# A change to a kernel

A Trainium2 kernel in raw Bass. Each change is traced through the code before it is run; then its result is given, and at the end why.

## The inputs

From the reference program:

~~~python
D_MODEL = 1024
BATCH = 1
SEQ = 512
DEPTH = 2
DEC_BATCH = 8
DEC_SEQ = 1
PAST_LEN = 512
PAGE_SIZE = 128
N_SB_LAYERS = (DEPTH + 1) // 2
N_RET_LAYERS = DEPTH // 2
SB_HEADS = 8
SB_HEAD_DIM = 64
SB_WIDTH = SB_HEADS * SB_HEAD_DIM
QBLOCK = 128
SB_BIAS_INIT = -6.0
POOL_WINDOWS = (2, 4, 8, 16)
POOL_GROUP = 128
POOL_WIDTH = len(POOL_WINDOWS) * POOL_GROUP
POOL_BUF = max(POOL_WINDOWS) - 1
EVEN_IN = 3 * SB_WIDTH + POOL_WIDTH
EVEN_MIX = SB_WIDTH + POOL_WIDTH
RET_HEADS = 4
RET_QK_DIM = 256
RET_V_DIM = 512
RET_QK_WIDTH = RET_HEADS * RET_QK_DIM
RET_V_WIDTH = RET_HEADS * RET_V_DIM
ODD_IN = 2 * RET_QK_WIDTH + 2 * RET_V_WIDTH
RET_CHUNK = 128
ROPE_BASE = 10000.0
D_FF = 2816
N_SUB = 3
NORM_EPS = 1e-6
kernel_name = 'hybrid_stickbreak_pool_retention_step'
_drawn_inputs = setup_inputs
def setup_inputs(seed: int = 0) -> dict:
    key = jax.random.key(seed)
    ks = jax.random.split(key, 22)
    f32 = jnp.float32
    n_pages = PAST_LEN // PAGE_SIZE
    n_used = DEC_BATCH * n_pages
    n_phys = n_used + max(1, n_used // 4)
    nrm = lambda k, shape, s: jax.random.normal(k, shape, f32) * s
    page_table = jax.random.permutation(ks[8], n_phys)[:n_used].reshape(DEC_BATCH, n_pages).astype(jnp.int32)
    return {
        'x_prompt': nrm(ks[0], (BATCH, SEQ, D_MODEL), 1.0),
        'x_sample': nrm(ks[1], (DEC_BATCH, DEC_SEQ, D_MODEL), 1.0),
        'c_prompt': nrm(ks[2], (BATCH, D_MODEL), 1.0),
        'c_sample': nrm(ks[3], (DEC_BATCH, D_MODEL), 1.0),
        'cache_k': nrm(ks[4], (N_SB_LAYERS, n_phys, PAGE_SIZE, SB_HEADS, SB_HEAD_DIM), 1.0),
        'cache_v': nrm(ks[5], (N_SB_LAYERS, n_phys, PAGE_SIZE, SB_HEADS, SB_HEAD_DIM), 1.0),
        'state_pool': nrm(ks[6], (N_SB_LAYERS, DEC_BATCH, POOL_BUF, POOL_WIDTH), 1.0),
        'state_ret': nrm(ks[7], (N_RET_LAYERS, DEC_BATCH, RET_HEADS, RET_QK_DIM, RET_V_DIM), 0.5),
        'page_table': page_table,
        'w_ada': nrm(ks[9], (DEPTH, D_MODEL, N_SUB * 3 * D_MODEL), 0.5 * D_MODEL ** -0.5),
        'b_ada': nrm(ks[10], (DEPTH, N_SUB * 3 * D_MODEL), 0.01),
        'norm_pre': 1.0 + nrm(ks[11], (DEPTH, N_SUB, D_MODEL), 0.05),
        'norm_post': 1.0 + nrm(ks[12], (DEPTH, N_SUB, D_MODEL), 0.05),
        'ffn_w_in': nrm(ks[13], (DEPTH, 2, D_MODEL, 2 * D_FF), D_MODEL ** -0.5),
        'ffn_w_out': nrm(ks[14], (DEPTH, 2, D_FF, D_MODEL), D_FF ** -0.5),
        'w_in_even': nrm(ks[15], (N_SB_LAYERS, D_MODEL, EVEN_IN), D_MODEL ** -0.5),
        'sb_bias': SB_BIAS_INIT + nrm(ks[21], (N_SB_LAYERS, SB_HEADS), 0.1),
        'pool_w': nrm(ks[16], (N_SB_LAYERS, len(POOL_WINDOWS), POOL_GROUP, POOL_GROUP), POOL_GROUP ** -0.5),
        'pool_scale': 1.0 + nrm(ks[17], (N_SB_LAYERS, POOL_WIDTH), 0.1),
        'w_out_even': nrm(ks[18], (N_SB_LAYERS, EVEN_MIX, D_MODEL), EVEN_MIX ** -0.5),
        'w_in_odd': nrm(ks[19], (N_RET_LAYERS, D_MODEL, ODD_IN), D_MODEL ** -0.5),
        'w_out_odd': nrm(ks[20], (N_RET_LAYERS, RET_V_WIDTH, D_MODEL), RET_V_WIDTH ** -0.5),
    }
def setup_inputs(seed=0):
    import zlib
    import numpy as np
    out = dict(_drawn_inputs(seed))
    spreads = {}
    factors = {'sb_bias': 8.0}
    for name, (base, spread) in spreads.items():
        noise = np.random.default_rng([zlib.crc32(name.encode()), seed]).standard_normal(out[name].shape)
        drawn = base * np.exp(spread * noise) if base else spread * noise
        out[name] = __import__('jax').numpy.asarray(drawn.astype(out[name].dtype))
    for name, factor in factors.items():
        out[name] = (out[name] * factor).astype(out[name].dtype)
    return out
~~~

## The kernel

This version passes the check below. Parts that the changes do not touch are left out, as marked.

~~~python
from contextlib import ExitStack
import concourse.bass as bass
from concourse import mybir
F32 = mybir.dt.float32
F32R = mybir.dt.float32r
I32 = mybir.dt.int32
ACT = mybir.ActivationFunctionType
ALU = mybir.AluOpType
AX = mybir.AxisListType
P = 128
DM = 1024
SEQ = 512
NS = 8
KC = DM // P
HP = SEQ // 2
HS = NS // 2
HT = HP + HS
FF = 2816
FC = FF // P
NB = 1 + NS
HEADS = 8
HD = 64
PAST = 512
PAGES = PAST // P
PHYS = 40
WINDOWS = (2, 4, 8, 16)
BUF = 15
RH = 4
RV = 512
VT = RV // P
EPS = 1e-6
W8 = 8 * P
W11 = 11 * P
PLAN = [("in0", 2 * FC, W8), ("out0", 16, W11), ("evin", 16, W8), ("evout", 8, W8),
        ("in1", 2 * FC, W8), ("out1", 16, W11), ("in2", 2 * FC, W8), ("out2", 16, W11),
        ("odin", 48, W8), ("odout", 16, W8), ("in3", 2 * FC, W8), ("out3", 16, W11)]
BASE, WIDTH = {}, []
# ... lines 38 to 40 left out
UNITS = len(WIDTH)
SUB = {"out0": 0, "evout": 1, "out1": 2, "out2": 3, "odout": 4, "out3": 5}
CHUNKS = 2 * 9 * KC
INPUTS = ["in0", "evin", "in1", "in2", "odin", "in3"]
CG = 32
GROUPS = CHUNKS // KC
def ada_slots(b):
    g = 3 * b + 2
    turn = [("turn", g)]
    if b == 5:
        return [turn]
    part = [[("block", 8 * g + 8 * n + k) for k in range(KC)] for n in (1, 2)]
    if INPUTS[b] == "evin":
        part = [[[c] for c in p[:6]] + [p[6:]] for p in part]
    else:
        part = [[[c] for c in p] for p in part]
    return [turn] + part[0] + [[("turn", g + 1)]] + part[1] + [[("turn", g + 2)]]
ADA = {n: ada_slots(b) for b, n in enumerate(INPUTS)}
def ada_at(name, i):
    return ADA[name][i] if i < len(ADA[name]) else []
def ada_loads(name, i):
    c0 = 24 * INPUTS.index(name) + 24
    end = c0 + 16 if name != "in3" else c0
    def reach(n):
        done = [c for step in ADA[name][:n] for what, c in step if what == "block"]
        return min(end, (done[-1] if done else c0 - 1) + 3)
    return range(reach(i - 1) if i else c0 + 1, reach(i))
def width(u):
    return WIDTH[u] if u < UNITS else 0
def decoder_step(nc, x_t, c_t, k_pages, v_pages, pool_past, ret_past, table, w_ada, b_ada, g_pre, g_post,
                 w_in, w_out, w_even, w_evout, w_odd, w_odout, bias_b, pool_w, pool_s, rope_c, rope_s, decay,
                 gammas, pool_r, y_t, k_t, v_t, pool_p, pool_n, ret_p, ret_n):
    with ExitStack() as ctx:
        def sem(name):
            return ctx.enter_context(nc.semaphore(name))
        top = [nc.sbuf_base + (-nc.sbuf_base) % 64]
        def at(name, shape, offset, dt=F32):
            return nc.alloc_sbuf_tensor_at(name, [P] + shape, dt, offset=offset)
        def size(shape):
            n = 4
            for d in shape:
                n *= d
            return n
        def sb(name, shape, dt=F32):
            t = at(name, shape, top[0], dt)
            top[0] += (size(shape) + 63) // 64 * 64
            return t
        X = sb("X", [KC, 2, HT])
        HH = sb("HH", [KC, 2, HT], F32R)
        low_at = top[0]
        HL = sb("HL", [KC, 2, HT], F32R)
        Y = at("Y", [KC, 2, HT], low_at)
        hi_at = low_at - size([KC, 2, HT])
        G_at = top[0]
        GH = sb("GH", [FC, 2, HT], F32R)
        GL = sb("GL", [FC, 2, HT], F32R)
        G_end = top[0]
        AFIRST = at("AFIRST", [16, W8], G_at)
        RAW = sb("RAW", [2, W11])
        WH = sb("WH", [2, W11], F32R)
        ads_at = top[0] + size([W8])
        WL = sb("WL", [2, W11], F32R)
        ADS = at("ADS", [2 * P], ads_at)
        AW = sb("AW", [2, W8])
        MOD = sb("MOD", [CHUNKS, NB])
        CS = at("CS", [KC, NB], G_at + size([16, W8]))
        CSP = sb("CSP", [KC, CG])
        SA1 = sb("SA1", [CHUNKS])
        SA2 = sb("SA2", [CHUNKS])
        ONES = sb("ONES", [P])
        ACC = sb("ACC", [2, HT])
        sq_at = top[0]
        SQ = sb("SQ", [2, 2, HT])
        sg_at = top[0]
        SG = sb("SG", [2, 2, HT])
        VAR = sb("VAR", [2, HT])
        RS = sb("RS", [2, HT])
        ns_at = top[0]
        NT = sb("NT", [2, HT])
        IDENT = sb("IDENT", [P])
        SR = sb("SR", [2, RV])
        assert top[0] <= nc.sbuf_usable_end, (top[0], nc.sbuf_usable_end)
        GAIN = at("GAIN", [96], ns_at)
        G32 = SQ
        g = G_at
        VF = at("VF", [4, SEQ], g)
        OH = at("OH", [KC, 2, HT], g, F32R)
        OL = at("OL", [KC, 2, HT], g + size([KC, 2, HT]), F32R)
        g += 2 * size([KC, 2, HT])
        QP = at("QP", [4, SEQ], g); g += size([4, SEQ])
        KP = at("KP", [4, SEQ], g); g += size([4, SEQ])
        VP = at("VP", [4, SEQ], g); g += size([4, SEQ])
        KV = at("KV", [2, PAGES, 4 * P], g); g += size([2, PAGES, 4 * P])
        QKVS = at("QKVS", [12, NS], g); g += size([12, NS])
        QB = at("QB", [4, NS, 2], g); g += size([4, NS, 2])
        BIAS = at("BIAS", [PAGES * NS * HEADS], g); g += size([256])
        TRI = at("TRI", [P], g); g += size([P])
        UP = at("UP", [4, 16 + SEQ], g); g += size([4, 16 + SEQ])
        US = at("US", [4, NS, 16], g); g += size([4, NS, 16])
        PWT = at("PWT", [4, P], g); g += size([4, P])
        RCP = at("RCP", [4, 16], g); g += size([4, 16])
        UD = at("UD", [4, NS], g); g += size([4, NS])
        OS = at("OS", [4, NS], g); g += size([4, NS])
        PSC = at("PSC", [4], g); g += 64
        PT = at("PT", [NS * PAGES], g, I32); g += size([32])
        assert g <= G_end, (g, G_end)
        LEN = [SEQ - P * j for j in range(4)]
        OFF = [sum(LEN[:j]) for j in range(4)]
        CAUSAL = sum(LEN)
        a = hi_at
        ZS = at("ZS", [2, CAUSAL], a); a += size([2, CAUSAL])
        SP = at("SP", [2, CAUSAL], a); a += size([2, CAUSAL])
        ZN = at("ZN", [3, 256], a); a += size([3, 256])
        OF = at("OF", [2, 2, HT], a); a += size([2, 2, HT])
        assert a <= G_at
        UA = at("UA", [4, 16 + SEQ], hi_at)
        UB = at("UB", [4, 16 + SEQ], hi_at + size([4, 16 + SEQ]))
        g = G_at
        O32 = at("O32", [16, 2, HT], g)
        OGL = at("OGL", [16, 2, HT], g, F32R)
        g += size([16, 2, HT])
        OGH = at("OGH", [16, 2, HT], g, F32R)
        QR = at("QR", [2, SEQ], g); g += size([2, SEQ])
        KR = at("KR", [2, SEQ], g); g += size([2, SEQ])
        QRS = at("QRS", [2, NS], g); g += size([2, NS])
        KRS = at("KRS", [2, NS], g); g += size([2, NS])
        PRD = at("PRD", [2, NS], g); g += size([2, NS])
        QKS = at("QKS", [3, NS], g); g += 128
        VSF = at("VSF", [4, NS], g); g += size([4, NS])
        VQ = at("VQ", [4, NS], g); g += size([4, NS])
        XS = at("XS", [2, 4, NS], g); g += size([2, 4, NS])
        KDEC = at("KDEC", [RH, 4], g); g += 64
        VR = at("VR", [4, RV], g); g += size([4, RV])
        KT = at("KT", [4, 2 * P], g); g += size([4, 2 * P])
        SGO = at("SGO", [4, 2, HT], g); g += size([4, 2, HT])
        OO = at("OO", [4, 2, HT], g)
        VFO = at("VFO", [4, 2, HT], g); g += size([4, 2, HT])
        SC = at("SC", [CAUSAL], g)
        RP = at("RP", [2, RV], g); g += size([CAUSAL])
        DEC = at("DEC", [SEQ], g); g += size([SEQ])
        COS = at("COS", [2, HT], g); g += size([2, HT])
        SIN = at("SIN", [2, HT], g); g += size([2, HT])
        TR = at("TR", [3, 2, HT], g); g += size([3, 2, HT])
        assert g <= G_end, (g, G_end)
        SEL = at("SEL", [NS, P], sq_at)
        VS = at("VS", [RV], ns_at)
        SR2 = at("SR2", [2, RV], sg_at)
        STATE = [SR[:, 0, :], SR[:, 1, :], SR2[:, 0, :], SR2[:, 1, :]]
        PS = [ctx.enter_context(nc.psum_tensor(f"PS{i}", [P, 2, 512], F32)) for i in range(4)]
        ST = PS[2]
        ADAP = PS[3]
# ... lines 192 to 201 left out
        gate_evac = sem("gate_evac"); up_evac = sem("up_evac"); gh_done = sem("gh_done"); gl_done = sem("gl_done")
# ... lines 203 to 207 left out
        h_ready = sem("h_ready")
# ... lines 209 to 223 left out
        EV = BASE["evin"]
        def even_sp(sp, load_unit, load_norm_chunks):
            load_unit("evin", 0, 0)
            load_unit("evin", 0, 1)
            load_norm_chunks(1)
            sp.wait_ge(h_ready, KC + 1)
            for dst, src in ((PWT[:], pool_w), (RCP[:], pool_r), (PSC[:], pool_s), (BIAS[:], bias_b),
                             (US[:, :, :, 0:BUF], pool_past), (PT[0:1, :], table)):
                sp.dma_start(dst, src).then_inc(ev_in, 16)
            for i in range(2, 16):
                load_unit("evin", i - i % 2, i % 2)
            for i in range(8):
                load_unit("evout", i - i % 2, i % 2)
        def even_pe(pe, products, ada_step):
            def scores_past(b):
                pe.wait_ge(qb_ready, 1)
                pe.wait_ge(kv_in[b % 2], 64 * (b // 2 + 1))
                for p in range(PAGES):
                    for t in range(4):
                        c = p * 64 + b * HEADS + 2 * t
                        last = nc.tensor.matmul(PS[2][:, 0, c:c + 2], KV[:, b % 2, p, t * P:(t + 1) * P],
                                                QB[:, t, b, :], start=True, stop=True)
                last.then_inc(kv_used, 1)
            def values_past(b):
                n = NS + b
                pe.wait_ge(kv_in[n % 2], 64 * (n // 2 + 1))
                for t in range(4):
                    for p in range(PAGES):
                        c = p * 64 + b * HEADS + 2 * t
                        last = nc.tensor.matmul(PS[3][:, 1, 64 + b * 8 + 2 * t:66 + b * 8 + 2 * t],
                                                KV[:, n % 2, p, t * P:(t + 1) * P], ZN[:, 2, c:c + 2],
                                                start=(p == 0), stop=(p == PAGES - 1))
                last.then_inc(kv_used, 1)
            for i in range(16):
                pe.wait_ge(lo_done, EV + i + 3)
                if i >= 2:
                    pe.wait_ge(ev_dve, i - 1)
                products(i % 2, i % 2, HH, HL, 0, KC, True, True, (h_ready, KC) if i == 0 else None)
                ada_step("evin", i)
                if 6 <= i < 14:
                    scores_past(i - 6)
            ada_step("evin", 16)
            pe.wait_ge(ident_ok, 3)
            pe.wait_ge(ev_act, 16)
            pe.wait_ge(ev_dve, 16)
            for i in range(4):
                for t in range(4):
                    last = nc.tensor.transpose(PS[i // 2][:, i % 2, t * P:(t + 1) * P],
                                               VF[:, t, i * P:(i + 1) * P], IDENT[:])
                last.then_inc(vt_done, 1)
            pe.wait_ge(zn_dve, 2)
            nc.tensor.matmul(PS[3][:, 0, 64:320], TRI[:], ZN[:, 1, :], start=True, stop=False)
            for p in range(1, PAGES):
                for q in range(p):
                    last = nc.tensor.matmul(PS[3][:, 0, 64 + 64 * q:128 + 64 * q], ONES[:],
                                            ZN[:, 1, 64 * p:64 * p + 64], start=False,
                                            stop=(p == PAGES - 1 and q == p - 1))
            last.then_inc(zn_sum, 1)
            pe.wait_ge(d_ready, 1)
# ... lines 283 to 285 left out
            for g in range(4):
                pe.wait_ge(vp_ready, g + 1)
                src = (UA, UB)[g % 2]
                nc.tensor.matmul(PS[g // 2][:, g % 2, 0:SEQ], PWT[:, g, :], src[:, g, 16:16 + SEQ],
                                 start=True, stop=True).then_inc(pool_mm, 1)
            def scores(h):
                t, r = h // 2, HD * (h % 2)
                for j in range(4):
                    n = 4 * h + j
                    if n >= 2:
                        pe.wait_ge(z_dve, n - 1)
                    nc.tensor.matmul(PS[0][:, j % 2, 0:LEN[j]], KP[r:r + HD, t, j * P:(j + 1) * P],
                                     QP[r:r + HD, t, j * P:SEQ], start=True, stop=True).then_inc(z_done, 1)
            pe.wait_ge(pool_evac, 4)
            scores(0)
# ... lines 301 to 329 left out
            for n in range(8):
                pe.wait_ge(lo_done, u0 + n + 3)
                pe.wait_ge(y_act, KC + n + 1)
                pe.wait_ge(y_dve, KC + n + 1)
                products(n % 2, n % 2, OH, OL, 0, KC, True, True)
        def halves(ap):
            return ap.rearrange("p (a b) -> p a b", a=2)
        def even_act(act, split_hi, evac_y, load_blocks):
            for i in range(16):
                u = EV + i + 2
                split_hi(u - u % 2, u % 2, width(u))
                act.wait_ge(unit_done, EV + i + 1)
                load_blocks("evin", i)
                dst = ((QP, KP, VF)[i // 4][:, i % 4, :] if i < 12 else UP[:, i % 4, 16:16 + SEQ])
# ... lines 344 to 350 left out
            def split_of(m, dst, cols):
                nc.scalar.activation(OH[:, dst, :, 0:cols], OF[:, m % 2, :, 0:cols], ACT.Copy).then_inc(oh_ready, 1)
# ... lines 353 to 364 left out
            def softplus(h):
                act.wait_ge(z_dve, 4 * h + 4)
                if h >= 2:
                    act.wait_ge(o_done, h - 1)
                nc.scalar.activation(SP[:, h % 2, :], ZS[:, h % 2, :], ACT.Abs).then_inc(z_act, 1)
                act.wait_ge(z_act, h + 1)
                nc.scalar.activation(SP[:, h % 2, :], SP[:, h % 2, :], ACT.Exp, scale=-1.0).then_inc(e_done, 1)
                act.wait_ge(e_done, h + 1)
                nc.scalar.activation(SP[:, h % 2, :], SP[:, h % 2, :], ACT.Ln, bias=ONES[:, 0:1]).then_inc(l_done, 1)
# ... lines 374 to 454 left out
            def split_ol(m, seq, dst, cols):
                dve.wait_ge(oh_ready, seq + 1)
                nc.vector.tensor_tensor(OL[:, dst, :, 0:cols], OF[:, m % 2, :, 0:cols],
                                        OH[:, dst, :, 0:cols].bitcast(F32), ALU.subtract).then_inc(ol_ready, 1)
            for g in range(4):
                split_ol(g, g, 4 + g, HT)
            def softplus(h):
                for j in range(4):
                    dve.wait_ge(z_done, 4 * h + j + 1)
                    nc.vector.tensor_scalar(ZS[:, h % 2, OFF[j]:OFF[j] + LEN[j]], PS[0][:, j % 2, 0:LEN[j]],
                                            HD ** -0.5, BIAS[:, h:h + 1], ALU.mult, ALU.add).then_inc(z_dve, 1)
                dve.wait_ge(l_done, h + 1)
                dve.wait_ge(z_dve, 4 * h + 4)
                nc.vector.scalar_tensor_tensor(SP[:, h % 2, :], ZS[:, h % 2, :], 0.0, SP[:, h % 2, :], ALU.max,
                                               ALU.add).then_inc(sp_done, 1)
# ... lines 470 to 495 left out
        def even_pool(pool):
            def mask(h, ready, done):
                pool.wait_ge(ready, h + 1)
                for j in range(4):
                    m = SP[:, h % 2, OFF[j]:OFF[j] + P]
                    last = nc.gpsimd.affine_select(out=m, in_=m, pattern=[[1, P]], compare_op=ALU.is_gt, fill=0.0,
                                                   base=0, channel_multiplier=-1)
                last.then_inc(done, 1)
            page = {}
            def pages(n):
                src = k_pages if n < NS else v_pages
                if n >= 2:
                    pool.wait_ge(kv_used, n - 1)
                for p in range(PAGES):
                    at_ = n % NS * PAGES + p
                    row = pool.value_load(PT[0:1, at_:at_ + 1], min_val=0, max_val=PHYS - 1)
                    pool.dma_start(KV[:, n % 2, p, :], src[bass.ds(row, 1)].rearrange(
                        "o p n -> (o p) n")).then_inc(kv_in[n % 2], 16)
            pool.wait_ge(h_ready, KC + 1)
            nc.gpsimd.memset(TRI[:], 1.0).then_inc(ident_ok, 1)
            pool.wait_ge(ident_ok, 2)
# ... lines 517 to 548 left out
        OD = BASE["odin"]
        def head_unit(h, i):
            return OD + 12 * h + i
        def odd_sp(sp, load_unit, load_norm_chunks):
            for h in range(RH):
                for i in range(12):
                    load_unit("odin", 12 * h + i - i % 2, i % 2)
                    if i == 1 and h == 0:
                        load_norm_chunks(4)
                        sp.wait_ge(h_ready, 4 * KC + 1)
                        for dst, src in ((COS[:], rope_c), (SIN[:], rope_s), (KDEC[:], gammas)):
                            sp.dma_start(dst, src).then_inc(od_in, 16)
                    if i == 2:
                        if h:
                            sp.wait_ge(sc_ready, 4 * h)
                        sp.dma_start(DEC[:], decay[h]).then_inc(dec_in, 16)
            for i in range(16):
                load_unit("odout", i - i % 2, i % 2)
        def odd_pe(pe, products, ada_step):
            for h in range(RH):
                for i in range(12):
                    u = head_unit(h, i)
                    pe.wait_ge(lo_done, u + 3)
                    if i in (2, 4):
                        pe.wait_ge(turn_half, 2 * h + i // 2)
                    elif i in (3, 5):
                        pe.wait_ge(rot, 2 * h + i // 2)
                    elif i > 5:
                        pe.wait_ge(vg_evac, 8 * h + i - 5)
                    if h and i < 2:
                        pe.wait_ge(oo_act, 4 * h)
                    products(i % 2, i % 2, HH, HL, 0, KC, True, True, (h_ready, 4 * KC) if h + i == 0 else None)
                    if i % 2:
                        ada_step("odin", 6 * h + i // 2)
                    if 4 <= i < 8:
                        t = i - 4
                        pe.wait_ge(rot, 2 * h + 2)
                        if t:
                            pe.wait_ge(kt_evac, 4 * h + t)
                        for d in range(2):
                            last = nc.tensor.transpose(PS[2][:, 0, d * P:(d + 1) * P],
                                                       KR[:, d, t * P:(t + 1) * P], IDENT[:])
                        last.then_inc(kt_done, 1)
                    if i == 8:
                        pe.wait_ge(prd_ready, h + 1)
                        nc.tensor.matmul(PS[3][:, 1, 128:144], ONES[:], PRD[:].rearrange("p a b -> p (a b)"),
                                         start=True, stop=True)
                        pe.wait_ge(vsf_ready, h + 1)
                        pe.wait_ge(kt_evac, 4 * h + 4)
                        for t in range(4):
                            last = nc.tensor.transpose(PS[2][0:NS, 0, t * P:(t + 1) * P], VSF[:, t, :], IDENT[:])
                        last.then_inc(vs_done, 1)
                        pe.wait_ge(vs_ready, h + 1)
                    if i >= 8:
                        t = i - 8
                        pe.wait_ge(vr_evac, 4 * h + t) if 4 * h + t else None
                        for f in range(4):
                            last = nc.tensor.transpose(PS[2][:, 0, f * P:(f + 1) * P],
                                                       VFO[:, f, t // 2, (t % 2) * P:(t % 2 + 1) * P], IDENT[:])
                        last.then_inc(vr_done, 1)
                        for k in range(4):
                            n = 16 * h + 4 * t + k
                            b, d = n % 16 // 2, n % 2
                            if d == 0:
                                if n:
                                    pe.wait_ge(st_new, n)
                                nc.tensor.matmul(PS[2][:, 1, :], SEL[0:NS, b, :], VS[0:NS, :],
                                                 start=True, stop=True).then_inc(vb_done, 1)
                            pe.wait_ge(st_in[n % 4], 16 * (n // 4 + 1))
                            for e in range(4):
# ... lines 619 to 657 left out
            for n in range(8):
                for half in range(2):
                    pe.wait_ge(lo_done, u0 + 2 * n + half + 3)
                    if half == 0:
                        pe.wait_ge(y_act, 4 * KC + n + 1)
# ... lines 663 to 665 left out
        def odd_act(act, split_hi, evac_y, rsqrt, counts, load_blocks):
            for h in range(RH):
                gamma = 1.0 - 2.0 ** (-5 - h)
                for i in range(12):
# ... lines 670 to 673 left out
                    if i >= 4:
                        act.wait_ge(unit_done, u - 1)
                        if i < 8:
                            nc.scalar.activation(VFO[:, i - 4], PS[i % 2][:, :, 0:HT], ACT.Copy).then_inc(vg_evac, 1)
# ... lines 678 to 707 left out
        def odd_dve(dve, split_lo, ada_evac, clear_acc, add_y, refine, counts):
# ... lines 709 to 734 left out
            for h in range(RH):
                gamma = 1.0 - 2.0 ** (-5 - h)
                for i in range(12):
                    u = head_unit(h, i) + 2
                    split_lo(u - u % 2, u % 2, width(u))
                    if i < 4:
                        if h + i == 0:
# ... lines 742 to 747 left out
                            last.then_inc(sel_ok, 1)
                        dve.wait_ge(unit_done, u - 1)
                        turn(i // 2, h, i)
                        if i == 3:
# ... lines 752 to 826 left out
        def odd_pool(pool):
            def state_in(n):
                pool.dma_start(STATE[n % 4], ret_past[n]).then_inc(st_in[n % 4], 16)
            pool.wait_ge(h_ready, 4 * KC + 1)
            for n in range(4):
                state_in(n)
# ... lines 833 to 852 left out
        def _(sp):
            def load_unit(name, i, s):
                src, first = unit_src[name]
                w = WIDTH[BASE[name]]
                row = src[first + i + s]
                u = BASE[name] + i
                sp.wait_ge(lo_done, u + s + 1)
                sp.dma_start(RAW[:, s, 0:w], row).then_inc(raw_in[s], 16)
            def load_norm_chunks(b):
                c0 = 16 + 24 * b
                for c in range(c0, c0 + KC + (b < 5)):
                    sp.wait_ge(ada_mm, c + 1)
                    sp.dma_start(AW[:, c % 2, :], w_ada[c]).then_inc(ada_in[c % 2], 16)
            def load_ffn(f, b):
                load_unit(f"in{f}", 0, 0)
                load_unit(f"in{f}", 0, 1)
                load_norm_chunks(b)
                with sp.Fori(1, FC) as j:
                    load_unit(f"in{f}", 2 * j, 0)
                    load_unit(f"in{f}", 2 * j, 1)
                with sp.Fori(0, 8) as i:
                    for s in range(2):
                        load_unit(f"out{f}", 2 * i, s)
# ... lines 876 to 895 left out
        def _(pe):
            def ada_block(c, w):
                g, k = c // KC, c % KC
                if k == 0 and g:
                    pe.wait_ge(mod_ready, g)
                for j in range(4):
                    last = nc.tensor.matmul(ADAP[CG * j:CG * j + CG, 0, 0:2 * P], CSP[:, k, :],
                                            w[:, 2 * P * j:2 * P * j + 2 * P], start=(k == 0), stop=(k == KC - 1),
                                            tile_position=(0, CG * j))
                last.then_inc(ada_mm, 1)
            def ada_turn(g):
                pe.wait_ge(ident_ok, 1)
                pe.wait_ge(ads_ready, g + 1)
                for h in range(2):
                    last = nc.tensor.transpose(ADAP[:, 0, 2 * P + h * P:3 * P + h * P], ADS[:, h * P:h * P + P],
                                               IDENT[:])
                last.then_inc(ada_turned, 1)
            def chunk(c):
                pe.wait_ge(ada_in[c % 2], 16 * (c // 2 - 7))
                ada_block(c, AW[:, c % 2, :])
            def ada_step(name, i):
                for what, n in ada_at(name, i):
                    if what == "turn":
                        ada_turn(n)
                    else:
                        chunk(n)
            def products(s, pair, xh, xl, k0, n, first, last_k, per_chunk=None):
                for k in range(n):
                    if per_chunk is not None:
                        pe.wait_ge(per_chunk[0], per_chunk[1] + k + 1)
                    for t, (w, x) in enumerate(((WH, xh), (WH, xl), (WL, xh))):
                        for half in range(2):
                            last = nc.tensor.matmul(
                                PS[pair][:, half, 0:HT], w[:, s, k * P:(k + 1) * P], x[:, k0 + k, half, :],
                                start=(first and k == 0 and t == 0), stop=(last_k and k == n - 1 and t == 2))
                last.then_inc(unit_done, 1)
            def ffn(f):
                u0, o0 = BASE[f"in{f}"], BASE[f"out{f}"]
                sub = SUB[f"out{f}"]
                def body(i, first):
                    for s in range(2):
                        j = 2 * i + s
                        u = u0 + 2 * j
                        wait_h = (h_ready, KC * sub) if first and s == 0 else None
                        pe.wait_ge(lo_done, u + 3)
                        pe.wait_ge(gate_evac, FC * f + j + 1)
                        products(0, 0, HH, HL, 0, KC, True, True, wait_h)
                        pe.wait_ge(lo_done, u + 4)
                        pe.wait_ge(up_evac, FC * f + j + 2)
                        products(1, 1, HH, HL, 0, KC, True, True)
                        ada_step(f"in{f}", 2 * i + s)
                for i in range(11):
                    body(i, i == 0)
                pe.wait_ge(gl_done, FC * (f + 1))
                with pe.Fori(0, 4) as i:
                    for s in range(2):
                        n = 2 * i + s
                        pe.wait_ge(y_act, KC * sub + n + 1)
                        pe.wait_ge(y_dve, KC * sub + n + 1)
                        for half in range(2):
                            pe.wait_ge(lo_done, o0 + 4 * i + 2 * s + half + 3)
                            products(half, s, GH, GL, 11 * half, 11, half == 0, half == 1)
            def sum_squares(src, start, stop):
                for half in range(2):
                    last = nc.tensor.matmul(ST[:, half, 0:HT], ONES[:], src[:, half, :], start=start, stop=stop)
                return last
            def boundary(b):
                if b > 0:
                    pe.wait_ge(acc_step, 9 * b)
                    sum_squares(ACC[:], True, True).then_inc(sum_done, 1)
                if 0 < b < 6:
                    for c in range(KC // 2):
                        chunk(16 + 24 * b + c)
                if b < 6:
                    for c in range(KC):
                        pe.wait_ge(sq_ready, KC * b + c + 1)
                        last = sum_squares(SQ[:, c % 2], c == 0, c == KC - 1)
                        last.then_inc(sq_used, 1)
                if b == 0:
                    for c in range(16):
                        pe.wait_ge(first_in[c // 4], 16)
                        ada_block(c, AFIRST[:, c, :])
                        if c % KC == KC - 1:
                            ada_turn(c // KC)
                if b < 6:
                    for c in range(KC // 2 if b else 0, KC):
                        chunk(16 + 24 * b + c)
            pe.wait_ge(silu_c, 1)
            pe.wait_ge(const_ok, 1)
            boundary(0)
            ffn(0)
            boundary(1)
            even_pe(pe, products, ada_step)
            boundary(2)
            ffn(1)
            boundary(3)
            ffn(2)
            boundary(4)
            odd_pe(pe, products, ada_step)
            boundary(5)
            ffn(3)
            boundary(6)
        @block.scalar
        def _(act):
            def split_hi(i, s, w):
                if w:
                    act.wait_ge(unit_done, i + s - 1)
                    act.wait_ge(raw_in[s], 8 * i + 16)
                    nc.scalar.activation(WH[:, s, 0:w], RAW[:, s, 0:w], ACT.Copy).then_inc(hi_done, 1)
            def first_units():
                for s in range(2):
                    act.wait_ge(raw_in[s], 16)
                    nc.scalar.activation(WH[:, s, 0:W8], RAW[:, s, 0:W8], ACT.Copy).then_inc(hi_done, 1)
            def evac_y(n, pair, sub, u):
                act.wait_ge(acc_step, 9 * sub + n + 1)
                act.wait_ge(mod_ready, 3 * sub + 3)
                act.wait_ge(unit_done, u + 1)
                nc.scalar.activation(SQ[:, pair], PS[pair][:, :, 0:HT], ACT.Square)
                nc.scalar.activation(Y[:, n, :, 0:HP], PS[pair][:, :, 0:HP], ACT.Copy,
                                     scale=MOD[:, 24 * sub + 16 + n, 0:1]).then_inc(y_act, 1)
            def load_blocks(name, i):
                for c in ada_loads(name, i):
                    act.wait_ge(ada_mm, c + 1)
                    act.dma_start(AW[:, c % 2, :], w_ada[c]).then_inc(ada_in[c % 2], 16)
            def ffn(f):
                u0, o0 = BASE[f"in{f}"], BASE[f"out{f}"]
                sub = SUB[f"out{f}"]
                def body(i, widths):
                    for s in range(2):
                        j = 2 * i + s
                        u = u0 + 2 * j
                        split_hi(u + 2, 0, widths[2 * s])
                        act.wait_ge(up_evac, FC * f + j + 1)
                        act.wait_ge(unit_done, u + 1)
                        load_blocks(f"in{f}", 2 * i + s)
                        nc.scalar.activation(SG[:, s], PS[0][:, :, 0:HT], ACT.Silu).then_inc(gate_evac, 1)
                        split_hi(u + 2, 1, widths[2 * s + 1])
                        act.wait_ge(up_evac, FC * f + j + 3)
                        act.wait_ge(const_ok, 1)
                        nc.scalar.activation(GH[:, j], G32[:, s], ACT.Copy).then_inc(gh_done, 1)
                for i in range(10):
                    body(i, [W8] * 4)
                body(10, [W8, W8, W11, W11])
                def body_out(i, widths):
                    for s in range(2):
                        n = 2 * i + s
                        u = o0 + 2 * n
                        split_hi(u + 2, 0, widths[2 * s])
                        split_hi(u + 2, 1, widths[2 * s + 1])
                        evac_y(n, s, sub, u + 1)
                with act.Fori(0, 3) as i:
                    body_out(i, [W11] * 4)
                nxt = width(o0 + 16)
                body_out(3, [W11, W11, nxt, nxt])
            def rsqrt(r):
                act.wait_ge(var_ok, r + 1)
                nc.scalar.activation(RS[:], VAR[:], ACT.Ln).then_inc(ln_ok, 1)
                act.wait_ge(ln_ok, r + 1)
                nc.scalar.activation(RS[:], RS[:], ACT.Exp, scale=-0.5).then_inc(exp_ok, 1)
            def boundary(b, counts):
                if b > 0:
                    rsqrt(counts["r"]); counts["r"] += 1
                if b < 6:
                    for c in range(KC):
                        if b > 0:
                            act.wait_ge(x_upd, KC * (b - 1) + c + 1)
                        if KC * b + c >= 2:
                            act.wait_ge(sq_used, KC * b + c - 1)
                        if b == 0 and c == 0:
                            act.wait_ge(x_in, 16)
                        nc.scalar.activation(SQ[:, c % 2], X[:, c], ACT.Square).then_inc(sq_ready, 1)
                    rsqrt(counts["r"]); counts["r"] += 1
                    if b == 0:
                        first_units()
                    act.wait_ge(mod_ready, 3 * b + 2)
                    for c in range(KC):
                        act.wait_ge(t_ready, KC * b + c + 1)
                        nc.scalar.activation(Y[:, c, :, 0:HP], Y[:, c, :, 0:HP], ACT.Identity,
                                             bias=MOD[:, 24 * b + c, 0:1],
                                             scale=MOD[:, 24 * b + 8 + c, 0:1]).then_inc(h32_ready, 1)
                    for c in range(KC):
                        act.wait_ge(samp, 2 * b + 2)
                        act.wait_ge(h32_ready, KC * b + c + 1)
                        nc.scalar.activation(HH[:, c], Y[:, c], ACT.Copy).then_inc(hh_ready, 1)
            counts = {"r": 0}
            act.wait_ge(c_in, 16)
# ... lines 1082 to 1097 left out
        def _(dve):
            def split_lo(i, s, w):
                if w:
                    dve.wait_ge(hi_done, i + s + 1)
                    nc.vector.tensor_tensor(WL[:, s, 0:w], RAW[:, s, 0:w], WH[:, s, 0:w].bitcast(F32),
                                            ALU.subtract).then_inc(lo_done, 1)
            def fill_mod(g):
                dve.wait_ge(ada_turned, g + 1)
                dst = MOD[:, KC * g:KC * g + KC, :].rearrange("p (j h) r -> p j h r", h=2)
                src = ADAP[:, 0, 2 * P:4 * P].rearrange("p (h j r) -> p j h r", h=2, r=CG)[:, :, :, 0:NB]
                bias = SA1[:, KC * g:KC * g + KC].rearrange("p (j h r) -> p j h r", h=2, r=1)
                gain = SA2[:, KC * g:KC * g + KC].rearrange("p (j h r) -> p j h r", h=2, r=1)
                nc.vector.tensor_tensor(dst, src, bias.to_broadcast([P, 4, 2, NB]), ALU.add).then_inc(mod_part, 1)
                dve.wait_ge(mod_part, g + 1)
                nc.vector.tensor_tensor(dst, dst, gain.to_broadcast([P, 4, 2, NB]), ALU.mult).then_inc(mod_ready, 1)
            def evac_rows(g):
                dve.wait_ge(ada_mm, KC * g + KC + 2)
                nc.vector.tensor_copy(ADS[:], ADAP[:, 0, 0:2 * P]).then_inc(ads_ready, 1)
            def ada_evac(name, i):
                for what, n in ada_at(name, i):
                    if what == "turn":
                        fill_mod(n)
                    elif n % KC == KC - 1:
                        evac_rows(n // KC)
            def clear_acc(sub):
                if sub:
                    dve.wait_ge(sum_done, sub)
                nc.vector.memset(ACC[:], 0.0).then_inc(acc_step, 1)
            def add_y(n, pair, sub):
                dve.wait_ge(y_act, KC * sub + n + 3)
                dve.wait_ge(mod_ready, 3 * sub + 3)
                nc.vector.tensor_tensor(
                    Y[:, n, :, HP:HT], PS[pair][:, :, HP:HT],
                    MOD[:, 24 * sub + 16 + n, 1:NB].rearrange("p (a b) -> p a b", a=2),
                    ALU.mult).then_inc(y_dve, 1)
                dve.wait_ge(acc_step, 9 * sub + n + 1)
                nc.vector.tensor_tensor(ACC[:], ACC[:], SQ[:, pair], ALU.add).then_inc(acc_step, 1)
            def ffn(f):
                u0, o0 = BASE[f"in{f}"], BASE[f"out{f}"]
                sub = SUB[f"out{f}"]
                def body(i, widths):
                    for s in range(2):
                        j = 2 * i + s
                        u = u0 + 2 * j
                        split_lo(u + 2, 0, widths[2 * s])
                        split_lo(u + 2, 1, widths[2 * s + 1])
                        dve.wait_ge(gate_evac, FC * f + j + 2)
                        dve.wait_ge(unit_done, u + 2)
                        nc.vector.tensor_tensor(G32[:, s], SG[:, s], PS[1][:, :, 0:HT],
                                                ALU.mult).then_inc(up_evac, 1)
                        ada_evac(f"in{f}", 2 * i + s)
                        dve.wait_ge(gh_done, FC * f + j + 1)
                        nc.vector.tensor_tensor(GL[:, j], G32[:, s], GH[:, j].bitcast(F32),
                                                ALU.subtract).then_inc(gl_done, 1)
                for i in range(10):
                    body(i, [W8] * 4)
                body(10, [W8, W8, W11, W11])
                clear_acc(sub)
                def body_out(i, widths):
                    for s in range(2):
                        n = 2 * i + s
                        u = o0 + 2 * n
                        split_lo(u + 2, 0, widths[2 * s])
                        split_lo(u + 2, 1, widths[2 * s + 1])
                        add_y(n, s, sub)
                with dve.Fori(0, 3) as i:
                    body_out(i, [W11] * 4)
                nxt = width(o0 + 16)
                body_out(3, [W11, W11, nxt, nxt])
            def variance(r, src, scale, eps):
                nc.vector.tensor_scalar(VAR[:], src, scale, eps, ALU.mult, ALU.add).then_inc(var_ok, 1)
            def refine(r):
                dve.wait_ge(exp_ok, r + 1)
                nc.vector.scalar_tensor_tensor(NT[:], RS[:], -0.5, VAR[:], ALU.mult, ALU.mult).then_inc(newton, 1)
                dve.wait_ge(newton, 3 * r + 1)
                nc.vector.tensor_tensor(NT[:], NT[:], RS[:], ALU.mult).then_inc(newton, 1)
                dve.wait_ge(newton, 3 * r + 2)
                nc.vector.scalar_tensor_tensor(RS[:], NT[:], 1.5, RS[:], ALU.add, ALU.mult).then_inc(newton, 1)
                dve.wait_ge(newton, 3 * r + 3)
            def boundary(b, counts):
                if b > 0:
                    r = counts["r"]; counts["r"] += 1
                    dve.wait_ge(sum_done, b)
                    variance(r, ST[:, :, 0:HT], 1.0 / DM, EPS)
                    refine(r)
                    for c in range(KC + 1):
                        if c < KC:
                            nc.vector.tensor_tensor(Y[:, c], Y[:, c], RS[:], ALU.mult).then_inc(y_scaled, 1)
                        if c > 0:
                            dve.wait_ge(y_scaled, KC * (b - 1) + c)
                            nc.vector.tensor_tensor(X[:, c - 1], X[:, c - 1], Y[:, c - 1],
                                                    ALU.add).then_inc(x_upd, 1)
                if b < 6:
                    r = counts["r"]; counts["r"] += 1
                    dve.wait_ge(sq_used, KC * (b + 1))
                    variance(r, ST[:, :, 0:HT], 1.0 / DM, EPS)
                    refine(r)
                    if b == 0:
                        dve.wait_ge(x_in, 16)
                    for c in range(KC):
                        nc.vector.tensor_tensor(Y[:, c], X[:, c], RS[:], ALU.mult).then_inc(t_ready, 1)
                    if b == 0:
                        for g in range(2):
                            evac_rows(g)
                            fill_mod(g)
                        for s in range(2):
                            split_lo(0, s, W8)
                    dve.wait_ge(mod_ready, 3 * b + 2)
                    dve.wait_ge(t_ready, KC * (b + 1))
                    for half in range(2):
                        cols = slice(1 + HS * half, 1 + HS * (half + 1))
                        ys = Y[:, :, half, HP:HT]
                        last = nc.vector.tensor_tensor(ys, ys, MOD[:, 24 * b + 8:24 * b + 16, cols], ALU.mult)
                    last.then_inc(samp, 1)
                    dve.wait_ge(samp, 2 * b + 1)
                    for half in range(2):
                        cols = slice(1 + HS * half, 1 + HS * (half + 1))
                        ys = Y[:, :, half, HP:HT]
                        last = nc.vector.tensor_tensor(ys, ys, MOD[:, 24 * b:24 * b + 8, cols], ALU.add)
                    last.then_inc(samp, 1)
                    dve.wait_ge(samp, 2 * b + 2)
                    for c in range(KC):
                        dve.wait_ge(hh_ready, KC * b + c + 1)
                        nc.vector.tensor_tensor(HL[:, c], Y[:, c], HH[:, c].bitcast(F32),
                                                ALU.subtract).then_inc(h_ready, 1)
                    evac_rows(3 * b + 2)
            nc.vector.memset(CSP[:], 0.0)
# ... lines 1225 to 1259 left out
        def _(pool):
            nc.gpsimd.memset(IDENT[:], 0.0).then_inc(ident_z, 1)
            pool.wait_ge(ident_z, 1)
            nc.gpsimd.affine_select(out=IDENT[:], in_=IDENT[:], pattern=[[-1, P]], compare_op=ALU.not_equal,
                                    fill=1.0, base=0, channel_multiplier=1).then_inc(ident_ok, 1)
            even_pool(pool)
            odd_pool(pool)
            for c in range(KC):
                pool.wait_ge(x_upd, 5 * KC + c + 1)
                pool.dma_start(y_t[:, c], X[:, c].rearrange("p a b -> p (a b)")).then_inc(y_out, 16)
_F = 4
def kernel(x_prompt, x_sample, c_prompt, c_sample, cache_k, cache_v, state_pool, state_ret, page_table, w_ada,
# ... lines 1272 to 1276 left out
    def np_(a):
        return np.asarray(a)
    def tokens(prompt, sample):
        k = prompt.shape[0] // P
        out = np.concatenate([prompt.reshape(k, P, 2, HP), sample.reshape(k, P, 2, HS)], axis=3)
        return out.transpose(1, 0, 2, 3)
    def units(w, ks, order=None):
        k, n = w.shape
        t = w.reshape(k // (ks * P), ks, P, n // P, P).transpose(3, 0, 2, 1, 4)
        if order is not None:
            t = t[order]
        return t.reshape(-1, P, ks * P)
# ... lines 1289 to 1296 left out
    half = P
# ... lines 1298 to 1308 left out
    arrays = {
# ... lines 1310 to 1326 left out
        "bias_b": np.broadcast_to(np.tile(np_(sb_bias)[0], PAGES * NS)[None], (P, 256)),
# ... lines 1328 to 1339 left out
    args = [nc.dram_tensor(n, a.shape, mybir.dt.from_np(a.dtype), kind="ExternalInput").ap() for n, a in arrays.items()]
    args += [nc.dram_tensor(f"out_{n}", shape, F32, kind="ExternalOutput").ap() for n, shape in outs.items()]
# ... lines 1342 to 1360 left out
~~~

## The check

Each version is built for the chip and then run in the instruction-level simulator with its race detector on. The run must end, and the outputs must be finite and agree with the reference within bounds. A version can fail by a data race, a semaphore race, a deadlock, NaN or inf, wrong values, a read of memory that it has not written, or a refusal by the build. The simulator fills memory that was never written with NaN and refuses most reads of bytes that still belong to an earlier tile.

## Change 1, to the kernel above

~~~diff
--- before.py
+++ after.py
@@ -234,7 +234,7 @@
                 load_unit("evin", i - i % 2, i % 2)
             for i in range(8):
                 load_unit("evout", i - i % 2, i % 2)
-        def even_pe(pe, products, ada_step):
+        def even_pe(pe, products, products_two, ada_step):
             def scores_past(b):
                 pe.wait_ge(qb_ready, 1)
                 pe.wait_ge(kv_in[b % 2], 64 * (b // 2 + 1))
@@ -255,10 +255,13 @@
                                                 start=(p == 0), stop=(p == PAGES - 1))
                 last.then_inc(kv_used, 1)
             for i in range(16):
-                pe.wait_ge(lo_done, EV + i + 3)
+                if i == 0:
+                    pe.wait_ge(lo_done, EV + 4)
+                    products_two(1)
                 if i >= 2:
+                    pe.wait_ge(lo_done, EV + i + 3)
                     pe.wait_ge(ev_dve, i - 1)
-                products(i % 2, i % 2, HH, HL, 0, KC, True, True, (h_ready, KC) if i == 0 else None)
+                    products(i % 2, i % 2, HH, HL, 0, KC, True, True)
                 ada_step("evin", i)
                 if 6 <= i < 14:
                     scores_past(i - 6)
@@ -564,10 +567,17 @@
                         sp.dma_start(DEC[:], decay[h]).then_inc(dec_in, 16)
             for i in range(16):
                 load_unit("odout", i - i % 2, i % 2)
-        def odd_pe(pe, products, ada_step):
+        def odd_pe(pe, products, products_two, ada_step):
             for h in range(RH):
                 for i in range(12):
                     u = head_unit(h, i)
+                    if h + i == 0:
+                        pe.wait_ge(lo_done, OD + 4)
+                        products_two(4)
+                    if h == 0 and i < 2:
+                        if i % 2:
+                            ada_step("odin", 0)
+                        continue
                     pe.wait_ge(lo_done, u + 3)
                     if i in (2, 4):
                         pe.wait_ge(turn_half, 2 * h + i // 2)
@@ -577,7 +587,7 @@
                         pe.wait_ge(vg_evac, 8 * h + i - 5)
                     if h and i < 2:
                         pe.wait_ge(oo_act, 4 * h)
-                    products(i % 2, i % 2, HH, HL, 0, KC, True, True, (h_ready, 4 * KC) if h + i == 0 else None)
+                    products(i % 2, i % 2, HH, HL, 0, KC, True, True)
                     if i % 2:
                         ada_step("odin", 6 * h + i // 2)
                     if 4 <= i < 8:
@@ -929,6 +939,17 @@
                                 PS[pair][:, half, 0:HT], w[:, s, k * P:(k + 1) * P], x[:, k0 + k, half, :],
                                 start=(first and k == 0 and t == 0), stop=(last_k and k == n - 1 and t == 2))
                 last.then_inc(unit_done, 1)
+            def products_two(b):
+                for k in range(KC):
+                    pe.wait_ge(h_ready, KC * b + k + 1)
+                    for s in range(2):
+                        for t, (w, x) in enumerate(((WH, HH), (WH, HL), (WL, HH))):
+                            for half in range(2):
+                                last = nc.tensor.matmul(
+                                    PS[s][:, half, 0:HT], w[:, s, k * P:(k + 1) * P], x[:, k, half, :],
+                                    start=(k == 0 and t == 0), stop=(k == KC - 1 and t == 2))
+                        if k == KC - 1:
+                            last.then_inc(unit_done, 1)
             def ffn(f):
                 u0, o0 = BASE[f"in{f}"], BASE[f"out{f}"]
                 sub = SUB[f"out{f}"]
@@ -936,24 +957,34 @@
                     for s in range(2):
                         j = 2 * i + s
                         u = u0 + 2 * j
-                        wait_h = (h_ready, KC * sub) if first and s == 0 else None
+                        if first and s == 0:
+                            pe.wait_ge(lo_done, u + 4)
+                            pe.wait_ge(gate_evac, FC * f + 1)
+                            pe.wait_ge(up_evac, FC * f + 2)
+                            products_two(sub)
+                            ada_step(f"in{f}", 0)
+                            continue
                         pe.wait_ge(lo_done, u + 3)
                         pe.wait_ge(gate_evac, FC * f + j + 1)
-                        products(0, 0, HH, HL, 0, KC, True, True, wait_h)
+                        products(0, 0, HH, HL, 0, KC, True, True)
                         pe.wait_ge(lo_done, u + 4)
                         pe.wait_ge(up_evac, FC * f + j + 2)
                         products(1, 1, HH, HL, 0, KC, True, True)
                         ada_step(f"in{f}", 2 * i + s)
                 for i in range(11):
                     body(i, i == 0)
-                pe.wait_ge(gl_done, FC * (f + 1))
                 with pe.Fori(0, 4) as i:
                     for s in range(2):
                         n = 2 * i + s
+                        if s == 0:
+                            pe.wait_ge(gate_evac, FC * (f + 1) + 1)
+                        else:
+                            pe.wait_ge(up_evac, FC * (f + 1) + 2)
                         pe.wait_ge(y_act, KC * sub + n + 1)
                         pe.wait_ge(y_dve, KC * sub + n + 1)
                         for half in range(2):
                             pe.wait_ge(lo_done, o0 + 4 * i + 2 * s + half + 3)
+                            pe.wait_ge(gl_done, FC * f + 11 * (half + 1))
                             products(half, s, GH, GL, 11 * half, 11, half == 0, half == 1)
             def sum_squares(src, start, stop):
                 for half in range(2):
@@ -985,13 +1016,13 @@
             boundary(0)
             ffn(0)
             boundary(1)
-            even_pe(pe, products, ada_step)
+            even_pe(pe, products, products_two, ada_step)
             boundary(2)
             ffn(1)
             boundary(3)
             ffn(2)
             boundary(4)
-            odd_pe(pe, products, ada_step)
+            odd_pe(pe, products, products_two, ada_step)
             boundary(5)
             ffn(3)
             boundary(6)
~~~

### Trace

1. Hunks in order.
 - `even_pe` takes `products_two`. At i=0 it waits `lo_done` EV+4 and calls `products_two(1)`. At i=1 only `ada_step` remains, and i>=2 keeps its waits and `products`.
 - `odd_pe` calls `products_two(4)` at h=0, i=0 and skips i<2 of that head by `continue`, with `ada_step("odin", 0)` at i=1.
 - The third hunk drops the `per_chunk` argument there.
 - New `products_two(b)`: k outer, slot s inner, PS[0] and PS[1], `unit_done` twice.
 - `ffn.body` uses it at j=0.
 - The out loop loses the leading `gl_done` wait and gains `gate_evac`, `up_evac` and a per-half `gl_done` wait.
 - The calls pass the new argument.

2. `products_two` arithmetic. For k=0 it waits `h_ready` KC*b+1, then issues slot 0 (6 matmuls, PS[0], two banks) and slot 1 (6 matmuls, PS[1]). k=3 repeats with both flags false, and k=7 has stop at t=2. `start=(k == 0 and t == 0)` fires once per half, and each half is one 2 KiB bank. Do interleaved groups clear each other? The Trainium skill (PSUM) says a first matmul clears only its own bank by quadrant. Four open groups in four banks stay independent, and each element sums the same products in the same k, t order.

3. `unit_done` ordering. At k=7, s=0's last matmul increments, then s=1's. The tensor engine skill page states that matmuls start and complete in program order, so unit u is counted before u+1, as consumers expect. ACT's `split_hi(u+2, 0)` waits `unit_done` u+1 and then overwrites WH slot 0. The remaining six matmuls read slot 1 only. The gate evacuation reads PS[0] while those matmuls write PS[1], which are different banks.

4. Can `lo_done` for the second unit hang, now that it precedes the first unit's products? The counter has an initial 2: a unit u is waited for as u+3, so units u and u+1 give u+4. For b=0, ACT's `first_units` covers both slots, and DVE runs `split_lo(0, s, W8)` for s=0,1 before HL, giving 4. After out0 and out2, `body_out(3, ...)` at n=7 splits o0+16 and o0+17; `split_hi(.., 1)` needs `unit_done` o0+16, meaning unit o0+15, already issued. SP loads both units before `load_norm_chunks`. For in1 and in3 the preceding split lies in left-out lines, but printed `body` at j=0 splits only u+2 and u+3, so units u and u+1 are split before it. Nothing there depends on the new unit.

5. First use of PS[1] earlier than before. The last readers are `evac_y(7)` on ACT and `add_y(7)` on DVE. DVE waits `y_act` before `add_y`; the `h_ready` increment comes later on DVE, after `acc_step`, `sum_done` and the boundary chain. `products_two` waits `h_ready` before any matmul, so PS[1] is free. In the ffn, `gate_evac` FC*f+1 and `up_evac` FC*f+2 are the prior totals (initial 1 and 2, seen from DVE's +2 and ACT's +3 waits), so they are already met.

6. Even loop, first trips. i=0: products for both units, then turn 5. i=1: chunk 48, whose `ada_block` waits `mod_ready` 6, produced by `fill_mod(5)`. That waits `ada_turned` 6, which PE issued at i=0. DVE's place in its loop is left out, but every PE product those early iterations could want (units EV and EV+1) is already issued before this wait, so the order asks for no more than the earlier one did. i=2: `lo_done` EV+5 and `ev_dve` 1 unchanged, and slot 0 and PS[0] are guarded. i=15 is unchanged.

7. Odd loop. At h=0, i=0 `continue` skips code guarded by i>=4 or i==8, and waits guarded by i>=2 or h>0; none applied to i<2. `ada_step("odin", 6*0 + 1//2)` equals index 0, which runs at i=1. i=2 resumes with `lo_done` OD+5 and `turn_half` 1. For h=1, i=0 it goes through `products` with `oo_act` 4. `turn` is left out; it gets the same PS[0], PS[1] contents after the same counts.

8. ffn j=0, then j=1. DVE at j=0 waits `gate_evac` FC*f+2 and `unit_done` u0+2; both units have been issued. PE at j=1 waits `lo_done` u0+5, `gate_evac` FC*f+2. ACT supplies the first split after unit u0 and the gate at its own pace; no wait points back at PE's j=1. `ada_step` index 0 stays after both products.

9. Out loop: is PS[0] free at n=0? `gate_evac` FC*(f+1)+1 is reached by the 22nd Silu, PS[0]'s last reader. At s=1, `up_evac` FC*(f+1)+2 is reached by the 22nd gate product, PS[1]'s last reader. Both are constants, true on later trips; n=2 and up also wait `y_act` n+1 and `y_dve` n+1 for evacuation two outputs back. Apart from the initial increments, producers are single-engine, so no other foreign increment meets these waits.

10. Do half 0 and half 1 read GH/GL soundly? Half 0 reads chunks 0..10 and waits `gl_done` FC*f+11. DVE increments after chunk 10, having waited `gh_done` for it, so GH follows too. Half 1 reads 11..21 after FC*f+22. While half 0 runs, ACT and DVE may still write chunk 21, which are other bytes.

11. What else did the removed leading wait protect? WH/WL slots: `lo_done` o0+3 guards slot 0, written in DVE's j=21. ADS shares the tail of WL slot 0 (columns from W8), but the last turn is at index 18 and `fill_mod` waits `ada_turned` before DVE reaches j=21. SQ is G32: ACT's `evac_y` waits `acc_step`, raised by `clear_acc` after the last GL subtraction. Y overlays HL: `evac_y` also waits `unit_done` of an out unit, after every reader of HL. `evac_y` needs `unit_done` u+1 for half 1, so the earlier half 0 does not release it.

12. Legality and names: `products_two` is defined within `_(pe)` before its calls; operands repeat `products`' shapes and dtypes. No space changes.

13. Weighing: no fault was found. The riskiest new access is the out product's half 0 writing PS[0] and reading GH/GL before the last chunk is ready; `pe.wait_ge(gate_evac, FC * (f + 1) + 1)` with `pe.wait_ge(gl_done, FC * f + 11 * (half + 1))` closes it. The remaining doubt is the left-out even and odd lines. The forecast is a pass.

Verdict before the run: it passes the check (chance of passing: 91 in 100).

### Result

The version passed the check. It also gave the right result on a Trainium2 chip.

## Why change 1 passed

A near version failed with a data race:

~~~text
PsumBankConflict: PSUM bank conflict (core 0): PE WRITE(PS0) and the earlier Activation READ(PS0) both use PSUM bank 0, partitions 0-31, and nothing orders them: the earlier instruction is Activation instruction #130 and engine PE is only synchronized with Activation instructions through #129.
Prior Instruction I-17825 : ACT Activation wait:S[unit_done]>=43 out=[dt.float32@SG_69_set+520:[[1040, 128], [1, 520]]] in=[dt.float32@PS0_set:[[1024, 128], [512, 2], [1, 260]], 0, 1, 0] func=ActivationFunctionType.Silu  update:S[gate_evac]++1
[cut]
~~~

From that version to this one:

~~~diff
--- before.py
+++ after.py
@@ -977,4 +977,8 @@
                     for s in range(2):
                         n = 2 * i + s
+                        if s == 0:
+                            pe.wait_ge(gate_evac, FC * (f + 1) + 1)
+                        else:
+                            pe.wait_ge(up_evac, FC * (f + 1) + 2)
                         pe.wait_ge(y_act, KC * sub + n + 1)
                         pe.wait_ge(y_dve, KC * sub + n + 1)
~~~

The exposed place is the first out product. `pe.wait_ge(gl_done, FC * (f + 1))` used to cover all 22 chunks before any out matmul. ACT copies chunk 21 into `GH` after the 22nd Silu in program order, and DVE subtracts after `gh_done`, so that wait also proved PS[0] read. The change lets half 0 start at `gl_done` FC*f+11, which proves only chunks 0 to 10. At n=0 with f=0, the `y_act` and `y_dve` waits ask for 1, which proves no evacuation of this sublayer. PE's last `gate_evac` wait, at j=21, asks for 22 and covers only the 21st Silu.

The near version stops there: the Silu with `S[unit_done]>=43` is j=21 (unit 42, plus 1), reading PS0, and PE writes PS0 unordered with it. PE knew ACT through #129, likely the weight split just before #130, learnt through `lo_done`.

`pe.wait_ge(gate_evac, FC * (f + 1) + 1)` asks for 23, reached only by the 22nd Silu, and closes it. The deciding rule is in the message and on the Trainium skill's PSUM page: two engines may not use one bank and quadrant at once. The near version on a chip: not run.

The trace in hindsight. The forecast was right. Step 9 decided it: it asked whether PS[0] is free at n=0 and closed that with the 22nd Silu and `gate_evac` FC*(f+1)+1, exactly the pair in the near version's message. Step 10's chunk counts for `gl_done` recount correctly.

Step 1 is false in one place: "The third hunk drops the `per_chunk` argument there". The `odd_pe` product line is in the fourth hunk; the third alters the signature and adds the skip.

Steps 4, 6 and 7 leaned partly on left-out lines (splits before in1 and in3, `even_dve`, `turn`). The pass settles those doubts for the simulator; the correct chip run agrees.

To carry over. When a wait for a whole result is split into waits for parts, list what else the old wait proved, here that the last ACT reader had left the PSUM bank, and check that each such fact still has its own wait before the first write.
